# A change to a kernel

A Trainium2 kernel in raw Bass. Each change is traced through the code before it is run; then its result is given, and at the end why.

## The inputs

From the reference program:

~~~python
D_MODEL = 1024
BATCH = 1
SEQ = 512
DEPTH = 1
HEAD_DIM = 64
ATTN_HEADS = 8
ATTN_KV_HEADS = 2
ATTN_GROUP = ATTN_HEADS // ATTN_KV_HEADS
RET_HEADS = 8
ATTN_WIDTH = ATTN_HEADS * HEAD_DIM
KV_WIDTH = ATTN_KV_HEADS * HEAD_DIM
RET_WIDTH = RET_HEADS * HEAD_DIM
MIX_WIDTH = ATTN_WIDTH + RET_WIDTH
IN_PROJ = ATTN_WIDTH + 2 * KV_WIDTH + 4 * RET_WIDTH
WINDOW = 128
BLOCK = 128
RET_CHUNK = 128
ROPE_THETA = 10000.0
D_FF = -(-8 * D_MODEL // (3 * 256)) * 256
EPS = 1e-6
NEG_INF = -1e30
D_FF_2 = 2816
MLSTM_HEADS = 4
MLSTM_DQK = 128
MLSTM_DV = 256
MLSTM_CHUNK = 64
CONV_WIDTH = 4
FOX_HEADS = 16
FOX_DH = 64
FOX_BLOCK = 128
N_MOD = 9
MLSTM_QK = MLSTM_HEADS * MLSTM_DQK
MLSTM_V = MLSTM_HEADS * MLSTM_DV
FOX_W = FOX_HEADS * FOX_DH
MIX_SPLITS = (MLSTM_QK, MLSTM_QK, MLSTM_V, MLSTM_V, MLSTM_HEADS, MLSTM_HEADS, FOX_W, FOX_W, FOX_W, FOX_HEADS, D_MODEL, D_MODEL)
MIX_WIDTH_2 = 2 * MLSTM_QK + 2 * MLSTM_V + 2 * MLSTM_HEADS + 3 * FOX_W + FOX_HEADS + 2 * D_MODEL
def setup_inputs(seed=0):
    out = dict(first_inputs(seed))
    for name, value in second_inputs(seed + 1).items():
        if name != "x":
            out[name + "_2"] = value
    return out
def setup_inputs(seed=0):
    import zlib
    import numpy as np
    out = dict(_drawn_inputs(seed))
    spreads = {}
    factors = {'attn_norm_w': 2.814,
     'q_norm_w': 8.0,
     'k_norm_w': 8.0,
     'attn_sink': 8.0,
     'ret_norm_w': 6.735,
     'ffn_norm_w': 4.19,
     'b_ada_2': 4.579,
     'ffn1_norm_g_2': 8.0,
     'mix_norm_g_2': 8.0,
     'conv_b_2': 64.0,
     'mlstm_norm_g_2': 64.0,
     'fox_q_norm_g_2': 8.0,
     'fox_k_norm_g_2': 8.0,
     'ffn2_norm_g_2': 8.0,
     'conv_w_2': 8.0}
    for name, (base, spread) in spreads.items():
        noise = np.random.default_rng([zlib.crc32(name.encode()), seed]).standard_normal(out[name].shape)
        drawn = base * np.exp(spread * noise) if base else spread * noise
        out[name] = __import__('jax').numpy.asarray(drawn.astype(out[name].dtype))
    for name, factor in factors.items():
        out[name] = (out[name] * factor).astype(out[name].dtype)
    return out
~~~

## The kernel

This version passes the check below. Parts that the changes do not touch are left out, as marked.

~~~python
from contextlib import ExitStack
import numpy as np
import concourse.bass as bass
from concourse import mybir
F32 = mybir.dt.float32
F32R = mybir.dt.float32r
BF16 = mybir.dt.bfloat16
ALU = mybir.AluOpType
ACT = mybir.ActivationFunctionType
AX = mybir.AxisListType
P = 128
S = 512
# ... lines 13 to 15 left out
DH = 64
# ... lines 17 to 23 left out
AH = 8
# ... lines 25 to 27 left out
DV = 256
# ... lines 29 to 57 left out
def build(nc, x_in, cols_in, const_in, rel_in, w_in, wd_in, ada_in, c_in, gates_in, out):
    ctx = ExitStack()
    with ctx:
        def sb(name, shape, dt=F32, scope=ctx):
            return scope.enter_context(nc.sbuf_tensor(name, shape, dt))
        sems = {}
        def sem(name):
            if name not in sems:
                sems[name] = ctx.enter_context(nc.semaphore(name))
            return sems[name]
# ... lines 68 to 72 left out
        identb = sb("identb", [P, P], BF16)
# ... lines 74 to 89 left out
        leb = sb("leb", [P, P], BF16)
# ... lines 91 to 182 left out
        fq = sb("fq", [P, 2, S], F32, fox)
        fk = sb("fk", [P, 2, S], F32, fox)
        fvraw = sb("fvraw", [P, S], F32, fox)
        fv = sb("fv", [P, NB, P], F32, fox)
        fprob = sb("fprob", [P, 2, S], F32, fox)
# ... lines 188 to 199 left out
        bank = [ctx.enter_context(nc.psum_tensor(f"bank{i}", [P, S], F32)) for i in range(8)]
# ... lines 201 to 220 left out
        FIRST = {1: "ff0", 2: "ff1", 3: "mlstm", 4: "ff2"}
# ... lines 222 to 231 left out
        def _(sp):
# ... lines 233 to 252 left out
            def down_loop(run, first=0):
                with sp.Fori(0, N_DOWN // 2 - first) as i:
                    for k in range(2):
                        load_down(run, i, 2 * first + k)
# ... lines 257 to 302 left out
            down_loop(0, first=2)
# ... lines 304 to 322 left out
            down_loop(1, first=3)
# ... lines 324 to 380 left out
        def _(pe):
            def slab(n, s, b, uses, ih, il, chunks, first=True, last=True, ready=None, part=None):
# ... lines 383 to 385 left out
                if lo == 0 and first:
                    pe.wait_ge(sem(f"evac{b}"), primed(uses))
                for j in range(lo, hi):
# ... lines 389 to 391 left out
                    W = slice(j * P, j * P + P)
                    for a, (w, v) in enumerate(((whi, ih), (whi, il), (wlo, ih))):
                        mm = nc.tensor.matmul(proj[b][:], w[:, s, W], v[:, k, :], start=first and j == 0 and a == 0,
                                              stop=last and j == len(chunks) - 1 and a == 2, skip_group_check=True)
                if hi == len(chunks):
                    mm.then_inc(sem("mm_done"), 1)
# ... lines 398 to 400 left out
            def first_norm_sum():
                pe.wait_ge(sem("ssum"), primed(KC - 1))
                nc.tensor.matmul(bank[4][:], ones[:], ssum[:], start=True, stop=False, skip_group_check=True)
                pe.wait_ge(sem("sq"), KC)
                nc.tensor.matmul(bank[4][:], ones[:], sqn[:, (KC - 1) % 2, :], start=False, stop=True,
                                 skip_group_check=True).then_inc(sem("norm_sum"), 1)
            def norm_sum(r):
                pe.wait_ge(sem("ssum"), primed(KC * (r + 1) - 1))
                nc.tensor.matmul(bank[6][:], ones[:], ssum[:], start=True, stop=True,
                                 skip_group_check=True).then_inc(sem("norm_sum"), 1)
            def unscaled(r, hi, lo, dst, first, last, done):
                for k in range(KC):
                    if first:
# ... lines 414 to 416 left out
                    for a, (w, v) in enumerate(((hi, xh), (hi, xl), (lo, xh))):
                        mm = nc.tensor.matmul(dst, w(k), v[:, k, :], start=k == 0 and a == 0, stop=k == KC - 1 and a == 2,
                                              skip_group_check=True)
                    if k == KC - 1:
                        mm.then_inc(sem(done), 1)
                    elif last:
                        mm.then_inc(sem("z_used"), 1)
# ... lines 424 to 428 left out
            def shift_columns(done, rows):
                pe.wait_ge(sem("shift_sum"), done)
                for j, n in enumerate(rows):
                    mm = nc.tensor.matmul(bank[5][0:n, 2 * j:2 * j + 2], shift_sums[:, j, 0:n], ones[:, 0:2], start=True, stop=True,
                                          skip_group_check=True)
                mm.then_inc(sem("shift_cols"), 1)
            def down(run):
                with pe.Fori(0, KC // 2) as i:
                    for s in range(2):
                        for f in range(2):
                            n = i * 4 + (SLAB[f"down{run}"] + 2 * s + f)
                            slab(n, f, s, i + (TILE[f"down{run}"] + s) // 2, acth, actl,
                                 range(f * HALF, f * HALF + HALF), first=f == 0, last=f == 1,
# ... lines 442 to 447 left out
            def sums_and_turn(p):
# ... lines 449 to 452 left out
                for e in range(2):
                    H, O = halves(e)
                    nc.tensor.matmul(bank[5 + p % 2 * 2][H, :], blk[O, O], rsq[O, :], start=True, stop=True,
                                     skip_group_check=True).then_inc(sem("rope_ss"), 1)
                for e in range(2):
                    H = halves(e)[0]
                    nc.tensor.matmul(bank[6][H, :], rot[H, H], rraw[H, p % 2, :], start=True, stop=True,
                                     skip_group_check=True).then_inc(sem("rope_rot"), 1)
            def win_scores(t, b, beside=lambda: None):
                lo, hi = keys(b)
                W = window(2 * b)
# ... lines 464 to 469 left out
                C = slice(lo * P, (hi + 1) * P)
                for e in range(2):
                    H = slice(e * DH, e * DH + DH)
                    nc.tensor.matmul(bank[2 + e][:, SINK - W:SINK], qall[H, t, b * P:(b + 1) * P], kf[H, C], start=True, stop=True,
                                     skip_group_check=True).then_inc(sem("scores"), 1)
                beside()
            def win_turn(t, k):
                pe.wait_ge(sem("probs_scaled"), primed(t * 8 + (k + 1)))
                if k >= 2:
                    pe.wait_ge(sem("pT_copied"), t * 8 + (k - 1))
# ... lines 480 to 485 left out
                tr.then_inc(sem("pT_ready"), 1)
            def win_values(t, b):
                lo, hi = keys(b)
                pe.wait_ge(sem("pT_copied"), t * 8 + (2 * b + 2))
# ... lines 490 to 494 left out
                for j in range(hi - lo + 1):
                    for e in range(2):
                        H = slice(e * DH, e * DH + DH)
                        mm = nc.tensor.matmul(bank[7][H, b * P:(b + 1) * P], vtok[:, lo + j, H], pT[:, e, j * P:(j + 1) * P],
                                              start=j == 0, stop=j == hi - lo, skip_group_check=True)
                mm.then_inc(sem("values"), 2)
# ... lines 501 to 509 left out
            def ret_scores():
                for b in range(NB):
                    for e in range(2):
                        H, B = slice(e * DH, e * DH + DH), slice(b * P, (b + 1) * P)
                        mm = nc.tensor.matmul(bank[2 + e][:, B], rkf[H, B], rqf[H, B], start=True, stop=True, skip_group_check=True)
                        if b == NB - 1:
                            mm.then_inc(sem("ret_scores"), 1)
            def ret_states(t):
# ... lines 518 to 520 left out
                for e in range(2):
                    for b in range(NB):
                        mm = nc.tensor.matmul(kv[:, e, :, b], kz[:, b, e, :], rvtok[:, b, e * DH:e * DH + DH], start=True, stop=True,
                                              skip_group_check=True)
                mm.then_inc(sem("ret_kv"), 1)
            def ret_inner(t):
                pe.wait_ge(sem("ret_decayed"), t * 2 + 2)
                for b in range(NB):
                    for e in range(2):
                        H, B = slice(e * DH, e * DH + DH), slice(b * P, (b + 1) * P)
                        nc.tensor.matmul(bank[4][H, B], rvtok[:, b, H], prob[:, e, B], start=b == 0, stop=False, skip_group_check=True)
            def ret_cross(t):
# ... lines 533 to 535 left out
                for c in range(NB):
                    for e in range(2):
                        H, C = slice(e * DH, e * DH + DH), slice(c * P, (c + 1) * P)
                        at = 1 + e * NB * DH + c
                        mm = nc.tensor.matmul(bank[4][H, C], rst[:, at:at + NB * (DH - 1) + 1:NB], qx[:, e, C], start=False,
                                              stop=c == NB - 1, skip_group_check=True)
                mm.then_inc(sem("ret_values"), 1)
# ... lines 543 to 546 left out
            def mixing_step(t, more=True):
                for b in range(NB):
# ... lines 549 to 552 left out
                    elif b + 1 < NB:
                        win_scores(t, b + 1, beside=lambda: win_values(t, b - 1))
# ... lines 555 to 603 left out
            mixing_step(AH // 2 - 1, more=False)
            for s, lo, hi in ((0, 0, 2), (0, 2, KC - 1), (1, 0, KC // 2), (0, KC - 1, KC), (1, KC // 2, KC)):
                if (s, lo) == (0, 2):
                    ret_sum(AH // 2 - 1)
                wide("out", 0, 2, s, ready=("y_lo", 0), ih=yh, il=yl, part=(lo, hi))
            with pe.Fori(0, N_OUT // 2 - 1) as i:
                for s in range(2):
                    wide("out", i, 2, s + 2, ih=yh, il=yl)
            def ff_slab(run, i, s):
                n = SLAB[f"ff{run}"] + s
                uses = (TILE[f"ff{run}"] + s) // 2 - (2 if s < 6 else 0)
                slab(i * 4 + n, s % 2, s % 2, i * 2 + uses, xh, xl, range(KC), ready=("x_lo", KC * (NORM[run] - 1)) if s == 4 else None)
            def ff_tiles(run):
                for s in range(4):
                    unscaled_slab(NORM[run], s, last=s == 3)
                for s in range(4, 8):
                    ff_slab(run, 0, s)
                with pe.Fori(0, FC // 2 - 2) as i:
                    for s in range(8, 12):
                        ff_slab(run, i, s)
            ff_tiles(0)
            down(0)
            shift_columns(4, (P,) * 4)
            ff_tiles(1)
            down(1)
            shift_columns(11, (P, P, 96) + (P,) * 4)
            for s in range(2):
                unscaled_slab(3, s)
            pe.wait_ge(sem("gates_split"), 2)
            unscaled(3, lambda k: ghi[:, k * 96:(k + 1) * 96], lambda k: glo[:, k * 96:(k + 1) * 96], bank[4][0:96, :], False, True, "gates")
            def mlstm_scores(hd, b):
                pe.wait_ge(sem("m_weighted"), primed(hd * NB + max(b - 1, 0)))
                nc.tensor.matmul(bank[2 + b % 2][:, 0:S - b * P], qk[:, 1, b * P:(b + 1) * P], qk[:, 0, b * P:S],
                                 start=True, stop=True).then_inc(sem("m_scores"), 1)
            def mlstm_values(hd, b):
                pe.wait_ge(sem("m_weighted"), primed(hd * NB + (b + 1)))
                for c in range(b, NB):
                    mm = nc.tensor.matmul(bank[4 + c][:, 0:DV + 1], sT[:, b % 2, (c - b) * P:(c - b + 1) * P], mv[:, b, :],
                                          start=b == 0, stop=b == c, skip_group_check=True)
                mm.then_inc(sem("m_values"), 1)
            def mlstm_turn_back(hd):
                pe.wait_ge(sem("m_scaled"), hd * NB + NB)
                for j in range(2):
                    for c in range(NB):
                        tr = nc.tensor.transpose(bank[2 + j][:, c * P:(c + 1) * P], hm[:, c, j * P:(j + 1) * P], ident[:])
                    tr.then_inc(sem("m_back"), 1)
            def mlstm_head(hd, first=False):
                head = sel[:, bass.ds(hd, 1), :].rearrange("p a n -> p (a n)")
                for s in range(2, 5):
                    wide("mlstm", hd, 6, s, early=first and s < 4, ready=("x_lo", KC * 2) if first and s == 2 else None)
                for j in range(2):
                    pe.wait_ge(sem(f"evac{j}"), primed(hd * 3 + (TILE["mlstm"] // 2 + 2)))
                    pe.wait_ge(sem("m_gated"), primed(hd * 2))
                    transpose_values(mvT[:, j, :], bank[2 + j], "m_turned")
                wide("mlstm", hd, 6, 5, part=(0, KC // 2))
                if first:
                    pe.wait_ge(sem("gate_rows"), 3)
                    for b in range(NB):
                        tr = nc.tensor.transpose(bank[6][:, b * 96:(b + 1) * 96], mf[:, b * P:(b + 1) * P], ident[0:96, 0:96])
                    tr.then_inc(sem("m_cols"), 1)
                    pe.wait_ge(sem("sel_ready"), MH)
                    pe.wait_ge(sem("m_rows"), 3)
                nc.tensor.matmul(bank[4][:], head, msM[:], start=True, stop=True).then_inc(sem("m_bcast"), 1)
                wide("mlstm", hd, 6, 5, part=(KC // 2, KC))
                pe.wait_ge(sem("m_qk"), primed(hd * 2 + 2))
                pe.wait_ge(sem("m_v"), hd * 2 + 2)
                mlstm_scores(hd, 0)
                mlstm_scores(hd, 1)
                if first:
                    pe.wait_ge(sem("m_acols"), 2)
                    pe.wait_ge(sem("rows_clear"), 2)
                for b in range(NB):
                    mlstm_values(hd, b)
                    if b + 2 < NB:
                        mlstm_scores(hd, b + 2)
                wide("mlstm", hd, 6, 6)
                wide("mlstm", hd, 6, 7, part=(0, 6))
                mlstm_turn_back(hd)
                wide("mlstm", hd, 6, 7, part=(6, KC))
            mlstm_head(0, first=True)
# ... lines 684 to 702 stand in the diff
                pe.wait_ge(sem("pT_copied"), t * 8 + (UA + k - 1))
                for j in range(b + 1):
                    tr = nc.tensor.transpose(bank[5 + k % 2][:, j * P:(j + 1) * P], fprob[:, k % 2, j * P:(j + 1) * P], ident[:])
                tr.then_inc(sem("pT_ready"), 1)
            def fox_values(t, g):
                pe.wait_ge(sem("pT_copied"), t * 8 + (UA + 4 * g + 4))
                if g == 0:
                    pe.wait_ge(sem("f_v"), t + 1)
                    pe.wait_ge(sem("yb_lo"), primed(t))
                last = 2 * g + 1
                for j in range(last + 1):
                    b0 = 1 if j == last else 0
                    for e in range(2):
                        H = slice(e * DH, e * DH + DH)
                        mm = nc.tensor.matmul(bank[7][H, (2 * g + b0) * P:(2 * g + 2) * P], fv[:, j, H],
                                              fpT[:, e, j, b0:2, :].rearrange("p b n -> p (b n)"),
                                              start=j == 0, stop=j >= 2 * g, skip_group_check=True)
                mm.then_inc(sem("values"), 4)
            def fox_squares(i, s):
                for k in (s - 1, s):
                    pe.wait_ge(sem(f"evac{k % 2}"), primed(i * 3 + (TILE["fox"] + k) // 2 + 1))
            def fox_sums(s):
                for j, dst in enumerate((bank[4], proj[s % 2])):
                    for e in range(2):
                        O, R = halves(e) if j else (halves(e)[0],) * 2
                        nc.tensor.matmul(dst[O, :], blk[R, R], fsq[R, j, :], start=True, stop=True,
                                         skip_group_check=True).then_inc(sem("f_ss"), 1)
            def fox_turn_values(t, i, s):
                pe.wait_ge(sem(f"evac{s % 2}"), primed(i * 3 + (TILE["fox"] + s) // 2 + 1))
                transpose_values(fvraw, bank[4], "f_vT")
            def fox_pair(i, tt, more=True):
# ... lines 734 to 749 stand in the diff
                        fox_scores(t + 1, 1 - tt, 0)
                    if more and b == 2:
                        fox_sums(s)
                    for j, lo, hi in BESIDE[b] if more else LAST_BESIDE[b]:
                        if more:
                            if (j, lo) == (2, 0):
                                pe.wait_ge(sem("f_ln"), t * 2 + 3)
                            wide("fox", i, 6, s + j, part=(lo, hi))
                        elif j == 1:
                            wide("merge", 0, 4, 1, ih=yah, il=yal, ready=("m_y", 0), part=(lo, hi))
                        else:
                            wide("merge", 0, 4, 2, part=(lo, hi))
                fox_values(t, 1)
            wide("fox", 0, 6, 2, part=(0, 7))
            fox_squares(0, 1)
            fox_sums(1)
            wide("fox", 0, 6, 2, part=(7, KC))
            pe.wait_ge(sem("f_ln"), 1)
            wide("fox", 0, 6, 3, part=(0, 4))
            pe.wait_ge(sem("m_gated"), primed(MH * 2))
            fox_scores(0, 0, 0)
            wide("fox", 0, 6, 3, part=(4, KC))
            with pe.Fori(0, FH // 4 - 1) as i:
                for tt in range(2):
                    fox_pair(i, tt)
            fox_pair(FH // 4 - 1, 0)
            fox_pair(FH // 4 - 1, 1, more=False)
            wide("merge", 0, 4, 3, ih=ybh, il=ybl, ready=("yb_lo", 0))
            with pe.Fori(0, KC - 1) as m:
                wide("merge", m, 4, 4)
                wide("merge", m, 4, 5, ih=yah, il=yal)
                wide("merge", m, 4, 6)
                wide("merge", m, 4, 7, ih=ybh, il=ybl)
            with pe.Fori(0, N_OUT // 2) as i:
                for s in range(2):
                    wide("out2", i, 2, s, ih=mgh, il=mgl, ready=("mg_lo", 0))
            ff_tiles(2)
            down(2)
        @block.scalar
        def _(act):
            def split(i, per, n0, k, width):
                s = (n0 + k) % 2
                act.wait_ge(sem(f"raw_in{s}"), i * (8 * per) + ((n0 + k) // 2 * 16 + 16))
                if not isinstance(i, int) or i * per + n0 + k >= 2:
                    act.wait_ge(sem("mm_done"), i * per + (n0 + k - 1))
                nc.scalar.activation(whi[:, s, 0:width], raw[:, s, 0:width], ACT.Copy).then_inc(sem("w_hi"), 1)
            def width(name):
                return DC if name.startswith("down") else WC
            def steps(name, per, count, body, after=None, i0=0):
                def ahead_in(i, last):
                    def ahead(k):
                        if last and k >= per - 2:
                            if after:
                                split(0, 2, SLAB[after], k - (per - 2), width(after))
                        else:
                            split(i, per, SLAB[name] + i0 * per + 2, k, width(name))
                    return ahead
                with act.Fori(0, count - 1) as i:
                    body(i, ahead_in(i, False))
                body(count - 1, ahead_in(count - 1, True))
            def matmuls(n):
                act.wait_ge(sem("mm_done"), n)
            def square_chunk(r, m, k):
                if r > 0 or m > 1:
                    act.wait_ge(sem("ssum"), primed(m + (KC * r - 2)))
                nc.scalar.activation(sqn[:, k, :], chunk(h, m), ACT.Square).then_inc(sem("sq"), 1)
            def inverse_root(name, i, src, dst, width):
                nc.scalar.activation(dst, src, ACT.Ln, scale=1.0 / width, bias=epsc[:]).then_inc(sem(name + "_ln"), 1)
                act.wait_ge(sem(name + "_ln"), i + 1)
                nc.scalar.activation(dst, dst, ACT.Exp, scale=-0.5).then_inc(sem(name + "_rstd"), 1)
            def z_high(r, m, weight):
                nc.scalar.activation(chunk(xh, m), chunk(h, m), ACT.Identity, scale=weight(m)).then_inc(sem("z_hi"), 1)
            def norm(r, shift=None, splits={}):
                act.wait_ge(sem("norm_sum"), primed(r + 1))
                inverse_root("norm", r, bank[6][:], rstd[:], D)
                if r != 3:
                    act.preload_act_table(ACT.Silu)
                if r == 1:
                    act.wait_ge(sem("c_in"), 16)
                    nc.scalar.activation(crow[:], crow[:], ACT.Silu).then_inc(sem("c_silu"), 1)
# ... lines 830 to 857 left out
            def rope_tile(p):
                matmuls(p + 1)
                act.wait_ge(sem("rope_out"), primed(max(p - 1, 0)))
                for e in range(2):
                    H, O = halves(e)
                    nc.scalar.activation(rsq[O, :], proj[p % 2][H, :], ACT.Square)
# ... lines 864 to 872 left out
            def win_exps(t, k):
# ... lines 874 to 876 left out
                W = window(k)
                nc.scalar.activation(prob[:, e, 0:W + 1], prob[:, e, 0:W + 1], ACT.Exp, bias=st[:, 1:2],
                                     accum_out=st[:, 2:3]).then_inc(sem("probs"), 1)
            def win_copy(t, k):
                act.wait_ge(sem("pT_ready"), t * 8 + (k + 1))
# ... lines 882 to 884 left out
                                     ACT.Copy).then_inc(sem("pT_copied"), 1)
# ... lines 886 to 893 left out
            def ret_key_decays():
                for d in range(2):
                    H = slice(d * DH, d * DH + DH)
                    nc.scalar.activation(zeta[:, d * RH:(d + 1) * RH], lg[:, d * RH:(d + 1) * RH], ACT.Exp,
                                         scale=rel[:, 4 * P + d:4 * P + d + 1]).then_inc(sem("ret_consts"), 1)
                    nc.scalar.activation(gam[H, :], lg[H, d * RH:(d + 1) * RH], ACT.Exp, scale=float(P)).then_inc(sem("ret_consts"), 1)
# ... lines 900 to 1060 left out
            def mlstm_head(hd, more=True, first=False):
                n = SLAB["mlstm"]
                for j in range(1 if first else 0, 2):
                    value_tile(hd, j)
                    split(hd, 6, n, j + 4, WC)
                if first:
# ... lines 1067 to 1080 left out
                if not first:
# ... lines 1082 to 1086 left out
                if first:
# ... lines 1088 to 1096 left out
                if first:
# ... lines 1098 to 1132 left out
            def fox_tile(p, i, s, j, later=False):
# ... lines 1134 to 1136 left out
                if j:
                    for e in range(2):
                        H, O = halves(e)
                        nc.scalar.activation(fsq[O, 1, :], proj[s % 2][H, :], ACT.Square, bias=c1("b_fox", i * 6 + s, rows=H))
# ... lines 1141 to 1153 left out
            mlstm_head(0, first=True)
# ... lines 1155 to 1157 left out
            UA = AH * NB
            def fox_exps(t, k):
                W = (k // 2 + 1) * P
                act.wait_ge(sem("negmax"), t * 8 + (UA + k + 1))
                st = stat[:, k % 2, :]
                nc.scalar.activation(fprob[:, k % 2, 0:W], fprob[:, k % 2, 0:W], ACT.Exp, bias=st[:, 1:2],
                                     accum_out=st[:, 2:3]).then_inc(sem("probs"), 1)
            def fox_copy(t, k):
                b, e = k // 2, k % 2
                act.wait_ge(sem("pT_ready"), t * 8 + (UA + k + 1))
                act.wait_ge(sem("values"), t * 8 + (UA + 4 * (b // 2)))
                nc.scalar.activation(fpT[:, e, 0:b + 1, b % 2, :], bank[5 + e][:, 0:(b + 1) * P].rearrange("p (j n) -> p j n", n=P),
                                     ACT.Copy).then_inc(sem("pT_copied"), 1)
            def fox_values(i, s):
                matmuls(i * 6 + (SLAB["fox"] + s + 1))
                nc.scalar.activation(fvraw[:], proj[s % 2][:], ACT.Identity,
                                     bias=c1("b_fox", i * 6 + s)).then_inc(sem(f"evac{s % 2}"), 1)
# ... lines 1175 to 1190 left out
            def fox_pair(i, tt, more=True):
                t = i * 2 + tt
                s = 3 * tt + 4
                for b in range(NB):
# ... lines 1195 to 1206 left out
                    if more and b == 2:
# ... lines 1208 to 1211 left out
                        fox_values(i, s + 1)
# ... lines 1213 to 1217 left out
                act.wait_ge(sem("values"), t * 8 + (UA + 8))
# ... lines 1219 to 1225 left out
            fox_values(0, 2)
# ... lines 1227 to 1230 left out
            with act.Fori(0, FH // 4 - 1) as i:
                for tt in range(2):
                    fox_pair(i, tt)
# ... lines 1234 to 1262 left out
        def _(dve):
# ... lines 1264 to 1284 left out
            def norm(r, weight, shift=None, beside=None):
# ... lines 1286 to 1293 left out
                first = SLAB[FIRST[r]] + 2
                dve.wait_ge(sem("norm_rstd"), r + 1)
                for c in range(KC):
                    scaled(c)
                    if c == 0 and r != 3:
                        weight_low(0, 2, first, 0)
                    if c == 5 and r != 3:
                        weight_low(0, 2, first, 1)
                for c in range(KC):
                    low(c)
                    if c == 1:
                        weight_low(0, 2, first, 0 if r == 3 else 2)
                if r == 3:
                    weight_low(0, 2, first, 1)
                    beside()
# ... lines 1309 to 1319 left out
            for e in range(2):
                H = slice(e * DH, e * DH + DH)
                V.tensor_copy(lgp[H, :].rearrange("p (d t) -> p d t", d=2), lg[H, :].rearrange("p (d t e) -> p d t e", d=2, e=2)[:, :, :, e]
# ... lines 1323 to 1348 left out
            def const_casts():
                dve.wait_ge(sem("const_in"), 16 * 3)
                V.tensor_copy(identb[:], ident[:])
                V.tensor_copy(leb[:], leconst[:]).then_inc(sem("const_ready"), 1)
# ... lines 1353 to 1386 left out
            def ret_turn_queries(t):
                dve.wait_ge(sem("rope_out"), primed(t * 2 + QT))
                dve.wait_ge(sem("evac0"), primed(t * 2 + (TILE["ret"] // 2 + 1)))
                for q in range(4):
                    R, O = slice(q * 32, q * 32 + 32), slice((q ^ 1) * 32, (q ^ 1) * 32 + 32)
# ... lines 1392 to 1409 left out
            def ret_queries(t):
                dve.wait_ge(sem("rope_out"), primed(t * 2 + (QT + 1)))
                for e in range(2):
                    H = slice(e * DH, e * DH + DH)
                    for d in range(2):
                        at = xi[:, bass.ds(t * (2 * P) + d * P, P)][H].unsqueeze(1).to_broadcast([DH, NB - 1, P])
                        C = slice((1 - d) * P, (NB - d) * P)
                        V.tensor_tensor(qx[d * DH:d * DH + DH, e, C].rearrange("p (b n) -> p b n", b=NB - 1),
                                        rqf[H, C].rearrange("p (b n) -> p b n", b=NB - 1), at, ALU.mult).then_inc(sem("ret_qx"), 1)
# ... lines 1419 to 1429 left out
            def ret_scans(t):
# ... lines 1431 to 1433 left out
                F, B = slice(0, DH), slice(DH, P)
# ... lines 1435 to 1440 left out
            def maxima(u, k, width, at=0):
                st = stat[:, k % 2, :]
                dve.wait_ge(sem("scores"), u + (k + 1))
                if not isinstance(u, int) or u + k > 0:
                    dve.wait_ge(sem("probs_scaled"), primed(u + (k - 1)))
# ... lines 1446 to 1448 left out
            def win_maxima(t, k):
                e, W, st = k % 2, window(k), stat[:, k % 2, :]
# ... lines 1451 to 1453 left out
                dve.wait_ge(sem("scores"), t * 8 + (k + 1))
                if t * 8 + k > 0:
                    dve.wait_ge(sem("probs_scaled"), primed(t * 8 + (k - 1)))
                V.tensor_tensor_reduce(prob[:, e, 0:W + 1], bank[2 + e][:, SINK - W:SINK + 1], wmask[:, at:at + W + 1], 1.0, -3.0e38,
# ... lines 1458 to 1460 left out
            def win_scale(t, k):
                st = stat[:, k % 2, :]
                W = window(k)
# ... lines 1464 to 1466 left out
                V.tensor_scalar(prob[:, k % 2, 0:W], prob[:, k % 2, 0:W], st[:, 5:6], None,
                                ALU.mult).then_inc(sem("probs_scaled"), 1)
# ... lines 1469 to 1567 left out
            def add_tiles(name, per, r, gate, first=0, low=False, after=lambda: None):
                if r is not None:
                    clear_sum(r)
                for i in range(first):
# ... lines 1572 to 1574 left out
                with dve.Fori(0, KC // 2 - 1 - first) as i:
                    for s in range(2):
                        add_tile(name, per, r, gate, i + first, s)
# ... lines 1578 to 1616 left out
            def ada_part(i, r0, s):
                dve.wait_ge(sem(f"ada_in{s % 2}"), i * 32 + ((r0 + s) // 2 * 16 + 16))
                W = adaw[:, s % 2, :]
                V.scalar_tensor_tensor(W, W, 1.0, crow[:], ALU.mult, ALU.mult,
# ... lines 1621 to 1650 left out
            add_tiles("out", 1, 1, lambda m: 1.0, first=1, low=True)
# ... lines 1652 to 1664 left out
            add_tiles("down0", 2, 2, lambda m: 1.0, first=1, after=second_pair)
# ... lines 1666 to 1689 left out
            add_tiles("down1", 2, 3, gate(0), first=1, after=last_three)
# ... lines 1691 to 1720 left out
            norm(3, lambda c: scl[:, KC + c:KC + c + 1], shift=3, beside=gates_scaled)
            matmuls(SLAB["mlstm"] + 2)
            V.tensor_tensor(qz[:, 0, CONV - 1:], bank[UNSCALED[0]][:], rstd[:], ALU.mult).then_inc(sem("evac0"), 1)
            dve.wait_ge(sem("z_bias"), 2)
            dve.wait_ge(sem("evac0"), primed(TILE["mlstm"] // 2 + 1))
            V.tensor_scalar(qz[:, 0, CONV - 1:], qz[:, 0, CONV - 1:], fb[:, 4:5], None, ALU.add).then_inc(sem("m_first"), 1)
            V.tensor_tensor(qz[:, 1, CONV - 1:], bank[UNSCALED[1]][:], rstd[:], ALU.mult).then_inc(sem("m_first"), 1)
            dve.wait_ge(sem("gates_out"), 2)
            V.scalar_tensor_tensor(zt[0:48, :], zg[0:48, :], -1.0, zg[0:48, :], ALU.mult, ALU.max).then_inc(sem("g_abs"), 1)
            weight_low(0, 2, SLAB["mlstm"], 4)
            dve.wait_ge(sem("m_first"), 1)
            convolve(0, 0)
            dve.wait_ge(sem("g_ln"), 2)
            V.scalar_tensor_tensor(lf[:], zg[0:48, :], 0.0, zt[0:48, :], ALU.min, ALU.subtract).then_inc(sem("log_f"), 1)
            dve.wait_ge(sem("pads"), 2)
            dve.wait_ge(sem("log_f"), 1)
            V.tensor_tensor_scan(cs[:], zrow[:], lf[:], 0.0, ALU.add, ALU.add).then_inc(sem("cum_f"), 1)
            H4, F4, A4 = slice(0, MH), slice(32, 32 + MH), slice(64, 64 + MH)
            dve.wait_ge(sem("cum_f"), 1)
            V.tensor_tensor(mf[A4, :], zi[:], cs[H4, :], ALU.subtract).then_inc(sem("gate_rows"), 1)
            dve.wait_ge(sem("gate_rows"), 1)
            V.tensor_tensor_scan(mf[H4, :], mf[A4, :], mf[A4, :], 0.0, ALU.max, ALU.max).then_inc(sem("gate_rows"), 1)
            dve.wait_ge(sem("gate_rows"), 2)
            V.tensor_tensor(mf[F4, :], cs[H4, :], mf[H4, :], ALU.add).then_inc(sem("gate_rows"), 1)
            dve.wait_ge(sem("gate_rows"), 3)
            rest = [mf[H4, :], zt[H4, :], zg[H4, :]]
            for j in range(3):
                V.tensor_copy(gsp[H4, j, :], rest[j]).then_inc(sem("row_split"), 1)
                if j < 2:
                    dve.wait_ge(sem("row_split"), primed(j + 1))
                    V.tensor_tensor(rest[j + 1], rest[j], gsp[H4, j, :], ALU.subtract).then_inc(sem("row_rest"), 1)
                    dve.wait_ge(sem("row_rest"), j + 1)
            weight_low(0, 2, SLAB["mlstm"], 5)
            def mlstm_head(hd, more=True):
                dve.wait_ge(sem("m_nM"), hd + 1)
                for b in range(NB):
                    ins = V.tensor_tensor(nMd[:, b * P:(b + 1) * P], nM[:, b * P:(b + 1) * P], ge[:], ALU.add)
                ins.then_inc(sem("m_nMd"), 1)
                for b in range(NB):
                    W = S - b * P
                    dve.wait_ge(sem("m_D"), hd * NB + (b + 1))
                    dve.wait_ge(sem("m_scores"), hd * NB + (b + 1))
                    dve.wait_ge(sem("m_values"), primed(hd * NB + max(b - 1, 0)))
                    V.scalar_tensor_tensor(sT[:, b % 2, 0:W], bank[2 + b % 2][:, 0:W], DQK ** -0.5, Dm[:, b % 2, 0:W], ALU.mult,
                                           ALU.mult).then_inc(sem("m_weighted"), 1)
                for c in range(NB):
                    dve.wait_ge(sem("m_values"), primed(hd * NB + (c + 1)))
                    V.tensor_copy(den[:, c:c + 1], bank[4 + c][:, DV:DV + 1]).then_inc(sem("m_den"), 1)
                dve.wait_ge(sem("m_acols"), 2)
                dve.wait_ge(sem("m_den"), hd * (NB + 3) + NB)
                V.scalar_tensor_tensor(rden[:], den[:], -1.0, den[:], ALU.mult, ALU.max).then_inc(sem("m_den"), 1)
                dve.wait_ge(sem("m_den"), hd * (NB + 3) + (NB + 1))
                V.tensor_tensor(den[:], rden[:], emmc[:, bass.ds(hd * NB, NB)], ALU.max).then_inc(sem("m_den"), 1)
                dve.wait_ge(sem("m_den"), hd * (NB + 3) + (NB + 2))
                V.reciprocal(rden[:], den[:]).then_inc(sem("m_rden"), 1)
                dve.wait_ge(sem("m_rden"), hd + 1)
                dve.wait_ge(sem("m_rstd"), hd + 1)
                V.tensor_tensor(hsc[:], hrs[:], rden[:], ALU.mult).then_inc(sem("m_den"), 1)
                dve.wait_ge(sem("m_den"), hd * (NB + 3) + (NB + 3))
                for c in range(NB):
                    V.tensor_scalar(hm[:, c, :], bank[4 + c][:, 0:DV], hsc[:, c:c + 1], None, ALU.mult).then_inc(sem("m_scaled"), 1)
                if more:
                    convolve(hd + 1, 0)
                dve.wait_ge(sem("m_sig"), hd * 2 + 2)
                dve.wait_ge(sem("m_y"), primed(hd * 2))
                for j in range(2):
                    dve.wait_ge(sem("m_back"), hd * 2 + (j + 1))
                    V.scalar_tensor_tensor(hn[:, j, :], bank[2 + j][:], c1("mlstm_norm", hd * 2 + j), so[:, j, :], ALU.mult,
                                           ALU.mult).then_inc(sem("m_gated"), 1)
                if more:
                    convolve(hd + 1, 1)
                for j in range(2):
                    dve.wait_ge(sem("m_yhi"), hd * 2 + (j + 1))
                    V.tensor_tensor(chunk(yal, hd * 2 + j), hn[:, j, :], chunk(yah, hd * 2 + j).bitcast(F32),
                                    ALU.subtract).then_inc(sem("m_y"), 1)
            convolve(0, 1)
            with dve.Fori(0, MH - 1) as hd:
                mlstm_head(hd)
            mlstm_head(MH - 1, more=False)
            UA = AH * NB
            def fox_maxima(t, par, k):
                e, W, st = k % 2, (k // 2 + 1) * P, stat[:, k % 2, :]
# ... lines 1803 to 1808 stand in the diff
                dve.wait_ge(sem("rowmax"), t * 8 + (UA + k + 1))
                V.tensor_scalar(st[:, 1:2], st[:, 0:1], -1.0, None, ALU.mult).then_inc(sem("negmax"), 1)
            def fox_scale(t, k):
                st = stat[:, k % 2, :]
                W = (k // 2 + 1) * P
                dve.wait_ge(sem("probs"), t * 8 + (UA + k + 1))
                V.reciprocal(st[:, 5:6], st[:, 2:3]).then_inc(sem("rden"), 1)
                dve.wait_ge(sem("rden"), t * 8 + (UA + k + 1))
                V.tensor_scalar(fprob[:, k % 2, 0:W], fprob[:, k % 2, 0:W], st[:, 5:6], None,
                                ALU.mult).then_inc(sem("probs_scaled"), 1)
            def fox_normed(p, par, j):
                dve.wait_ge(sem("f_rstd"), p * 2 + (2 - j))
                V.scalar_tensor_tensor((fq, fk)[j][:, par, :], fraw[:, j, :], c1(("fox_q", "fox_k")[j], p), frs[:, j, :], ALU.mult,
                                       ALU.mult).then_inc(sem("f_qk"), 1)
            def fox_pair(i, tt, more=True):
                t = i * 2 + tt
                s = SLAB["fox"] + 3 * tt + 4
                for b in range(NB):
                    if b > 0:
                        fox_scale(t, 2 * b)
                        fox_scale(t, 2 * b + 1)
                    if more and b == 2:
                        weight_low(i, 6, s, 2)
                    if b + 1 < NB:
                        fox_maxima(t, tt, 2 * b + 2)
                        fox_maxima(t, tt, 2 * b + 3)
                    if more and b == 0:
                        weight_low(i, 6, s, 1)
                if more:
                    for j in (1, 0):
                        fox_normed(t + 1, 1 - tt, j)
                    weight_low(i, 6, s, 3)
                    fox_maxima(t + 1, 1 - tt, 0)
                    fox_maxima(t + 1, 1 - tt, 1)
                    fox_scale(t + 1, 0)
                    fox_scale(t + 1, 1)
                dve.wait_ge(sem("yb_hi"), t + 1)
                V.tensor_tensor(chunk(ybl, t), bank[7][:], chunk(ybh, t).bitcast(F32), ALU.subtract).then_inc(sem("yb_lo"), 1)
            dve.wait_ge(sem("q_scale"), 2)
            dve.wait_ge(sem("f_stored"), 16)
            for j in (1, 0):
                fox_normed(0, 0, j)
            for k in range(2):
                fox_maxima(0, 0, k)
            weight_low(0, 6, SLAB["fox"], 4)
            for k in range(2):
                fox_scale(0, k)
            for i in range(FH // 4 - 1):
                for tt in range(2):
                    fox_pair(i, tt)
            fox_pair(FH // 4 - 1, 0)
            fox_pair(FH // 4 - 1, 1, more=False)
            def branch(m, j):
                matmuls(m * 4 + (SLAB["merge"] + 2 * j + 2))
                dve.wait_ge(sem("mg"), primed(m))
                dve.wait_ge(sem("evac0"), primed(m * 2 + (TILE["merge"] // 2 + j + 1)))
                V.tensor_tensor(br[:, j, :], proj[1][:], sg[:, j, :], ALU.mult).then_inc(sem("evac1"), 1)
            def merged(m):
                dve.wait_ge(sem("evac1"), primed(m * 2 + (TILE["merge"] // 2 + 2)))
                dve.wait_ge(sem("mg_lo"), primed(m))
                V.tensor_tensor(mg[:, 0, :], br[:, 0, :], br[:, 1, :], ALU.add).then_inc(sem("mg"), 1)
                dve.wait_ge(sem("mg_hi"), m + 1)
                V.tensor_tensor(chunk(mgl, m), mg[:, 0, :], chunk(mgh, m).bitcast(F32), ALU.subtract).then_inc(sem("mg_lo"), 1)
            dve.wait_ge(sem("evac1"), primed(TILE["merge"] // 2 + 1))
            dve.wait_ge(sem("mg_sig"), 2)
            V.tensor_tensor(br[:, 0, :], br[:, 0, :], sg[:, 0, :], ALU.mult).then_inc(sem("mg_first"), 1)
            branch(0, 1)
            dve.wait_ge(sem("mg_first"), 1)
            merged(0)
            with dve.Fori(0, KC - 1) as i:
                for j in range(2):
                    branch(i + 1, j)
                merged(i + 1)
            add_tiles("out2", 1, 4, gate(1))
            norm(4, lambda c: scl[:, 2 * KC + c:2 * KC + c + 1], shift=6)
            ff_products(2)
            add_tiles("down2", 2, None, gate(2))
def constants():
    p = np.arange(P)
    ident = np.eye(P, dtype=np.float32)
# ... lines 1889 to 1977 left out
~~~

## The check

Each version is built for the chip and then run in the instruction-level simulator with its race detector on. The run must end, and the outputs must be finite and agree with the reference within bounds. A version can fail by a data race, a semaphore race, a deadlock, NaN or inf, wrong values, a read of memory that it has not written, or a refusal by the build. The simulator fills memory that was never written with NaN and refuses most reads of bytes that still belong to an earlier tile.

## Change 1, to the kernel above

~~~diff
--- before.py
+++ after.py
@@ -684,19 +684,28 @@
             with pe.Fori(0, MH - 1) as i:
                 mlstm_head(i + 1)
             UA = AH * NB
-            def fox_scores(t, tt, b, beside=lambda: None):
+            def fox_scores(t, tt, b, beside=lambda: None, mask_first=False):
                 W = (b + 1) * P
                 pe.wait_ge(sem("rowmax"), t * 8 + (UA + 2 * b))
                 if b == 0:
                     pe.wait_ge(sem("f_qk"), primed(t * 2 + 2))
+                if mask_first:
+                    fox_masks(W, True)
                 for e in range(2):
                     H = slice(e * DH, e * DH + DH)
-                    nc.tensor.matmul(bank[2 + e][:, 0:W], fq[H, tt, b * P:W], fk[H, tt, 0:W], start=True, stop=False,
-                                     skip_group_check=True)
+                    mm = nc.tensor.matmul(bank[2 + e][:, 0:W], fq[H, tt, b * P:W], fk[H, tt, 0:W], start=not mask_first,
+                                          stop=mask_first, skip_group_check=True)
+                    if mask_first:
+                        mm.then_inc(sem("scores"), 1)
                 beside()
+                if not mask_first:
+                    fox_masks(W, False)
+            def fox_masks(W, first):
                 for e in range(2):
-                    nc.tensor.matmul(bank[2 + e][:, W - P:W], identb[:], leb[:], start=False, stop=True,
-                                     skip_group_check=True).then_inc(sem("scores"), 1)
+                    mm = nc.tensor.matmul(bank[2 + e][:, W - P:W], identb[:], leb[:], start=first, stop=not first,
+                                          skip_group_check=True)
+                    if not first:
+                        mm.then_inc(sem("scores"), 1)
             def fox_turn(t, k):
                 b = k // 2
                 pe.wait_ge(sem("probs_scaled"), primed(t * 8 + (UA + k + 1)))
@@ -734,16 +743,17 @@
                 t = i * 2 + tt
                 s = 3 * tt + 4
                 for b in range(NB):
+                    if b == 0:
+                        fox_scores(t, tt, 1)
                     fox_turn(t, 2 * b)
                     fox_turn(t, 2 * b + 1)
                     if b == 0:
                         fox_turn_values(t, i, s - 2)
-                        fox_scores(t, tt, 1)
                     elif b + 1 < NB:
                         if more and b == 2:
                             fox_squares(i, s)
                         if b == 2:
-                            fox_scores(t, tt, b + 1, beside=lambda: fox_values(t, 0))
+                            fox_scores(t, tt, b + 1, beside=lambda: fox_values(t, 0), mask_first=True)
                         else:
                             fox_scores(t, tt, b + 1)
                     elif more:
@@ -1803,6 +1813,8 @@
                 if k < 2:
                     dve.wait_ge(sem(f"f_in{par}"), t * 8 + (16 - 8 * par))
                 dve.wait_ge(sem("scores"), t * 8 + (UA + k + 1))
+                if k in (2, 3):
+                    dve.wait_ge(sem("pT_ready"), t * 8 + (UA + k - 1))
                 dve.wait_ge(sem("probs_scaled"), primed(t * 8 + (UA + k - 1)))
                 V.tensor_tensor_reduce(fprob[:, e, 0:W], bank[2 + e][:, 0:W], fbias[:, par, e, 0:W], 1.0, -3.0e38, ALU.subtract, ALU.max,
                                        accum_out=st[:, 0:1]).then_inc(sem("rowmax"), 1)
~~~

### Trace

1. Hunks in order.
 - `fox_scores` gains `mask_first`. It selects the order of the score and mask matmuls into `bank[2]` and `bank[3]`, their start/stop flags, and which instruction increments `scores`.
 - New helper `fox_masks(W, first)` holds the `identb`/`leb` matmul into `bank[2 + e][:, W - P:W]`.
 - In PE `fox_pair`, `fox_scores(t, tt, 1)` moves ahead of both `fox_turn` calls and `fox_turn_values`. The b=3 scores get `mask_first=True`, with `fox_values(t, 0)` still beside them.
 - In DVE `fox_maxima`, k=2 and k=3 gain a wait on `pT_ready`.

2. Name and operand check. `fox_masks` is defined after `fox_scores` but before the first call, `fox_scores(0, 0, 0)`, so the closure resolves. Its operands are those of the removed matmul: 128 contraction rows, 128 output partitions, 128 columns. For b=3, W=512, so the mask covers columns 384:512. The score covers 0:512 fp32, which is exactly one 2 KiB bank.

3. Do the accumulate flags give score plus mask? With `mask_first`, the first instruction is the mask with start=True, stop=False, and the score follows with start=False, stop=True. The Trainium skill's PSUM page says a start matmul clears the written bits of the whole bank on the quadrants it writes and sets bits on its own columns. A later matmul without it adds where a bit is set and overwrites where it is clear. The mask writes all 128 partitions, so all four quadrants are cleared and bits stand only on 384:512. The score then overwrites 0:384 and adds on 384:512. Stale b=2 values in 0:384 are not added. The result equals the old one: unmasked places hold 0 plus the score.

4. Does the simulator clear beyond the addressed columns? `ret_inner` shows the same dependence: `start=b == 0`, with b=1..3 writing other column blocks of `bank[4]` under start=False. Wrong sums would appear there if clearing stopped at the first block. That agrees with step 3.

5. Count of `scores`. In the mask-first form each e increments once on the score matmul, and `fox_masks(W, True)` increments nothing. In the other form each mask increments once, and the score does not. Both give 2 per b, 8 per t. At t=0, b=3 brings 38 to 40, and DVE k=6 waits for 39, k=7 for 40. The increment is on the last write to each bank, so DVE reads bank 2 only while PE writes other banks, such as bank 3 or later `bank[7]`. No bank collision arises.

6. Is bank 2/3 free when the early mask writes? The call stands after `pe.wait_ge(sem("rowmax"), t * 8 + (UA + 2 * b))`, which is 38 for t=0, b=3. Value 38 means maxima k=0..5 have completed, k=4 and k=5 being the last readers. The mask is behind the wait, so this write is ordered.

7. The moved b=1 scores. The wait is `rowmax` 34 at t=0, reached after DVE `fox_maxima(0, 0, 0)` and k=1, which run before the pairs. At t=1 the wait is 42, reached by `fox_maxima(t + 1, ...)` at the end of DVE pair 0. Those need `scores` 42, which PE issues in pair 0 at b=3 through `fox_scores(t + 1, 1 - tt, 0)`. Operands `fq` and `fk` of parity tt were covered by the `f_qk` wait at b=0 of the same t. Turns write banks 5 and 6, value transposes write bank 4; neither touches bank 2 or 3.

8. What did the old position protect? DVE k=2 writes `fprob[:, 0, 0:256]` while `fox_turn(t, 0)` reads `fprob[:, 0, 0:128]`. Formerly `scores` 35 came from a matmul after that turn on PE. Now 35 can arrive before the turn, so is the write exposed? The new wait is `pT_ready >= t * 8 + (UA + k - 1)`: k=2 gives 33, k=3 gives 34 at t=0. `UA` = 32 and the window part produces 4 * 8 = 32 turns; turn k brings the count to 32+k+1, so turn 0 gives 33 and turn 1 gives 34. The increment sits on `tr`, the last transpose, and the skill's TensorE page states that matmuls complete in program order. Each parity is therefore closed exactly. The ACT wait on `pT_ready` uses the same unprimed counting.

9. Other parities. k=4 and k=5 wait for b=2 scores, still after turns 2 and 3. k=6 and k=7 wait for b=3 scores, after turns 4 and 5. k=0 and k=1 of t+1 follow turns 6 and 7. The omission of these from the new wait is harmless.

10. Did anything else lean on `scores` following `fox_turn_values`? ACT `fox_values` overwrites `fvraw` only after `mm_done` of a slab issued on PE after those transposes. The fill of `fv` is signalled through `f_vT`, whose consumer lines are left out and unchanged; the read in `fox_values` still waits `f_v`. Completing b=3 scores before `fox_values(t, 0)` exposes only `fprob` and `stat`, not `fpT`; `fox_copy` keeps its own `values` wait.

11. Deadlock question. DVE at k=2 waits for turn 0. Turn 0 needs `probs_scaled` for scale 0, which DVE executed before the pair, and an older `pT_copied`. Turn 1 needs `pT_copied` 32 at t=0, already reached. PE reaches them after b=1 scores, whose `rowmax` is already earned. The old `scores` wait implied the same turns plus the value transposes, so the new graph is weaker. For b=3, `rowmax` 38 does not depend on `fox_values(t, 0)`, and ACT copy k=4 waiting `values` 36 is served before turn 6, as before. No cycle closes.

12. Last pair with more=False, t=7: base 88. k=2 waits `pT_ready` 89, turn 0 gives 89; the b=3 scores end at 96. Nothing differs by trip.

13. Weighing. The riskiest new access is the DVE write of `fprob` at k=2,3 against the PE turns, closed by the added `pT_ready` wait. The reversed accumulation is closed by the whole-bank clearing of bits. The forecast is a pass.

Verdict before the run: it passes the check (chance of passing: 91 in 100).

### Result

The version passed the check. It also gave the right result on a Trainium2 chip.

## Why change 1 passed

A near version failed with a data race:

~~~text
RaceCondition: Single-core race (core 0)
WRITE(fprob) without proper synchronization with prior op READ(fprob) which is PE instruction #5155, but this WRITE is only synchronized with PE instructions through #5153.
Prior Instruction I-3923 :  PE Matmult wait:S[pT_copied]>=R[PE_tmp_3920] out=[dt.float32@bank5_set:[[512, 128], [1, 128]]] in=[dt.float32@ident_set:[[128, 128], [1, 128]], dt.float32@fprob_set:[[1024, 128], [1, 128]]] start_tensor_calc=True stop_tensor_calc=True is_transpose=True tile_size=(128, 128) tile_position=(0, 0)  update:S[pT_ready]++1
[cut]
~~~

From that version to this one:

~~~diff
--- before.py
+++ after.py
@@ -1814,4 +1814,6 @@
                     dve.wait_ge(sem(f"f_in{par}"), t * 8 + (16 - 8 * par))
                 dve.wait_ge(sem("scores"), t * 8 + (UA + k + 1))
+                if k in (2, 3):
+                    dve.wait_ge(sem("pT_ready"), t * 8 + (UA + k - 1))
                 dve.wait_ge(sem("probs_scaled"), primed(t * 8 + (UA + k - 1)))
                 V.tensor_tensor_reduce(fprob[:, e, 0:W], bank[2 + e][:, 0:W], fbias[:, par, e, 0:W], 1.0, -3.0e38, ALU.subtract, ALU.max,
~~~

The easiest place to break is the early b=1 call. PE now issues `fox_scores(t, tt, 1)` before `fox_turn(t, 0)` and `fox_turn(t, 1)`, so `scores` no longer tells DVE that those transposes have read `fprob`. At t=0, k=2 writes `fprob[:, 0, 0:256]`, while turn 0 reads `fprob[:, 0, 0:128]`. Its `probs_scaled` wait of `primed(33)` covers only DVE's own scaling.

The added wait `pT_ready >= t * 8 + (UA + k - 1)` closes this: 33 for k=2 and 34 for k=3, exactly turns 0 and 1. The increment sits on the last transpose, and a semaphore update on an engine instruction fires at completion (the Trainium skill, PSUM page).

The near version lacks only this wait. Its message names an `fprob` write against a PE transpose into bank 5 that increments `pT_ready`. It is likely k=2 against turn 0: PE order is mask e=0, mask e=1, turn 0, which fits synchronization through #5153 with the read at #5155.

In the passing original, the b=1 scores stood after both turns, so the `scores` wait gave this order. The later k values keep that order.

The mask-first sum holds by the same page's rule: the mask's start clears the bank's bits, so the score overwrites columns 0:384 and adds on 384:512.

The trace in hindsight. The forecast was right. Step 8 decided it: it asked what the old position protected, found `fprob`, and matched 33 and 34 to turns 0 and 1. Step 9 correctly excluded the other k values. The simulator pass and the separate chip run bear out the mask-first sum of steps 3 and 4. The completed run settles the deadlock question of step 11. Step 10's `fvraw` order rests partly on the left-out `BESIDE` table and on unprinted `f_vT` lines. Step 7's claim that value transposes write bank 4 is supported by the printed `transpose_values(fvraw, bank[4], "f_vT")`.

To carry over. When a matmul whose semaphore releases another engine is moved ahead of reads on the same queue, list the buffers that this semaphore protected implicitly, and check that each overwriting instruction comes behind a wait that covers the displaced read.
